# A change to a kernel

A Trainium2 kernel in Tile. Each change is traced through the code before it is run; then its result is given, and at the end why.

## The inputs

From the reference program:

~~~python
D_MODEL = 1024
BATCH = 1
SEQ = 256
DEPTH = 1
CHUNK = 64
N_META = 16
Q_BLOCK = 128
HEAD_DIM = 64
N_HEADS_FOX = 8
N_HEADS_SB = 8
WIDTH_FOX = N_HEADS_FOX * HEAD_DIM
WIDTH_SB = N_HEADS_SB * HEAD_DIM
D_FF = 2816
CONV_WIDTH = 3
EPS = 1e-6
SPLIT_SIZES = (WIDTH_FOX, WIDTH_FOX, WIDTH_FOX, N_HEADS_FOX,
               WIDTH_SB, WIDTH_SB, WIDTH_SB, D_MODEL, D_MODEL)
PROJ_WIDTH = sum(SPLIT_SIZES)
SPLIT_POINTS = tuple(sum(SPLIT_SIZES[:i + 1]) for i in range(len(SPLIT_SIZES) - 1))
PLE_DIM = 256
N_DIFF_HEADS = 8
DIFF_HEAD_DIM = 64
DIFF_V_DIM = 2 * DIFF_HEAD_DIM
N_RET_HEADS = 4
RET_KEY_DIM = 128
RET_VAL_DIM = 2 * RET_KEY_DIM
D_FF_2 = 4 * D_MODEL
RET_CHUNK = 128
DIFF_QK_W = N_DIFF_HEADS * 2 * DIFF_HEAD_DIM
DIFF_V_W = N_DIFF_HEADS * DIFF_V_DIM
RET_QK_W = N_RET_HEADS * RET_KEY_DIM
RET_V_W = N_RET_HEADS * RET_VAL_DIM
D_IN = sum(IN_SPLITS)
_drawn_inputs = setup_inputs
def setup_inputs(seed=0):
    out = dict(first_inputs(seed))
    for name, value in second_inputs(seed + 1).items():
        if name != "x":
            out[name + "_2"] = value
    return out
def setup_inputs(seed=0):
    import zlib
    import numpy as np
    out = dict(_drawn_inputs(seed))
    spreads = {}
    factors = {'conv_b': 3.039,
     'g_mix_2': 5.298,
     'lam_q1_2': 200.0,
     'lam_k1_2': 5.993,
     'lam_q2_2': 40.84,
     'lam_k2_2': 23.877,
     'g_diff_sub_2': 190.3,
     'g_ret_sub_2': 37.996,
     'g_mlp_2': 13.837,
     'g_ple_2': 200.0,
     'w_ple_gate_2': 31.568,
     'p_2': 8.0,
     'w_ple_2': 8.0}
    for name, (base, spread) in spreads.items():
        noise = np.random.default_rng([zlib.crc32(name.encode()), seed]).standard_normal(out[name].shape)
        drawn = base * np.exp(spread * noise) if base else spread * noise
        out[name] = __import__('jax').numpy.asarray(drawn.astype(out[name].dtype))
    for name, factor in factors.items():
        out[name] = (out[name] * factor).astype(out[name].dtype)
    return out
~~~

## The kernel

This version passes the check below. Parts that the changes do not touch are left out, as marked.

~~~python
from contextlib import ExitStack
import numpy as np
import concourse.bass as bass
import concourse.bass_isa as bass_isa
import concourse.tile as tile
from concourse import mybir
from concourse._compat import with_exitstack
F32 = mybir.dt.float32
F32R = mybir.dt.float32r
BF16 = mybir.dt.bfloat16
AF = mybir.ActivationFunctionType
ALU = mybir.AluOpType
AX = mybir.AxisListType
PSUM = bass.MemoryType.PSUM
P = 128
D = 1024
KD = D // P
L1 = 272
T0 = 14
NQ = L1 - T0
N2 = 256
FF1 = 2816
KF1 = FF1 // P
FF2 = 4096
KF2 = FF2 // P
EPS = 1e-6
NEG = -1.0e30
# ... lines 28 to 35 stand in the diff
def f32(ap):
    return ap.bitcast(F32)
class Weights:
    def __init__(self, nc, raw, hi, lo, plan):
        self.nc, self.rawp, self.hip, self.lop = nc, raw, hi, lo
        self.plan = plan
        self.raw, self.parts = {}, {}
        self.loaded = 0
        self.units = 0
        self.todo = []
        self.at = 0
    def load(self, upto):
        while self.loaded < min(upto, 2 * len(self.plan)):
            i, half = divmod(self.loaded, 2)
            src, nk, ncol = self.plan[i]
            k0, k1 = (nk // 2, nk) if half else (0, nk // 2)
            t = self.rawp.tile([P, SLAB // 2], F32, tag="raw", name="raw")
            v = t[:, :(k1 - k0) * ncol].rearrange("p (k c) -> p k c", k=k1 - k0)
            self.nc.sync.dma_start(v, src[k0 * P:k1 * P, :].rearrange("(k p) c -> p k c", p=P))
            self.raw[self.loaded] = t
            self.loaded += 1
    def split_unit(self):
        i, half = divmod(self.units, 2)
        if i >= len(self.plan):
            return
        _, nk, ncol = self.plan[i]
# ... lines 62 to 64 left out
        hi, lo = self.parts[i]
# ... lines 66 to 72 left out
    def finish(self):
        for lo, w, hi in self.todo:
            self.nc.vector.tensor_tensor(lo, w, f32(hi), ALU.subtract)
        self.todo = []
# ... lines 77 to 83 stand in the diff
        self.finish()
    def next(self):
        i = self.at
        while self.units < 2 * (i + 1):
            self.split_unit()
            self.finish()
        self.at = i + 1
        _, nk, ncol = self.plan[i]
        hi, lo = self.parts.pop(i)
        return (hi[:, :nk * ncol].rearrange("p (k c) -> p k c", k=nk),
# ... lines 94 to 108 stand in the diff
        for g in gens:
            try:
                next(g)
                keep.append(g)
            except StopIteration:
                pass
        return keep
    def evac(self):
# ... lines 117 to 134 stand in the diff
    def drain(self):
        while self.queue or self.active:
            self.tick()
@with_exitstack
# ... lines 139 to 142 left out
):
    nc = tc.nc
    ctx.enter_context(tc.manual_schedule())
    cp = ctx.enter_context(tc.tile_pool(name="const", bufs=1))
    up = ctx.enter_context(tc.tile_pool(name="act", bufs=1))
    rawp = ctx.enter_context(tc.tile_pool(name="rawp", bufs=RAW))
    hip = ctx.enter_context(tc.tile_pool(name="hip", bufs=3))
    lop = ctx.enter_context(tc.tile_pool(name="lop", bufs=3))
    tp = ctx.enter_context(tc.tile_pool(name="tmp", bufs=2))
    sp = ctx.enter_context(tc.tile_pool(name="small", bufs=2))
    mmp = ctx.enter_context(tc.tile_pool(name="mm", bufs=4, space=PSUM))
    atp = ctx.enter_context(tc.tile_pool(name="at", bufs=4, space=PSUM))
    V, A, T, G = nc.vector, nc.scalar, nc.tensor, nc.gpsimd
    w_in, w_in_2 = w_in[0], w_in_2[0]
    plan = []
    def cols(w, c0, n, k0=0, nk=KD):
        plan.append((w[k0 * P:(k0 + nk) * P, c0:c0 + n], nk, n))
    def all_cols(w, c0, width, step=256, nk=KD):
        for c in range(c0, c0 + width, step):
# ... lines 162 to 169 stand in the diff
    all_cols(w_in, 3080, 2048)
    all_cols(w_o_fox[0], 0, D, 512, 4)
    all_cols(w_o_sb[0], 0, D, 512, 4)
    all_cols(w_out[0], 0, D)
    all_cols(w_ple[0], 0, D, 1024, 2)
    for i in range(FF1 // 256):
        cols(w_up[0], i * 256, 256)
        cols(w_up[0], FF1 + i * 256, 256)
# ... lines 178 to 184 stand in the diff
    all_cols(w_ff1[0], 0, FF2)
    for c in range(0, D, 256):
        for k in range(0, KF2, 8):
            cols(w_ff2[0], c, 256, k)
    all_cols(w_ple_gate[0], 0, D)
    ws = Weights(nc, rawp, hip, lop, plan)
    side = Side()
    def unit(tag, dtype=F32, shape=(P, KD, N2)):
        return up.tile(list(shape), dtype, tag=tag, name=tag)
    tab = cp.tile([P, 256], F32, name="tab")
    ident, ntri = tab[:, 0:128], tab[:, 128:256]
# ... lines 196 to 212 stand in the diff
        G.dma_start(grow[r0:r0 + n, 1, :], ap.rearrange("(k p) -> k p", p=P))
    for a in range(2):
        G.dma_start(grow[44 * a:44 * a + 44, 2, :], conv_w[0, a].rearrange("(k p) -> k p", p=P))
    G.dma_start(grow[0:44, 3, :], conv_w[0, 2].rearrange("(k p) -> k p", p=P))
# ... lines 217 to 220 left out
    G.dma_start(dist, table[:, 1092:1476])
    bf = cp.tile([8, 1], F32, name="bf")
    G.dma_start(bf, b_forget.rearrange("a h -> h a"))
    lamv = cp.tile([1, 4, 64], F32, name="lamv")
# ... lines 225 to 239 stand in the diff
    u7 = unit("u7", shape=(P, 2048))
    vext2 = u7[0:16, 0:1024].rearrange("p (h c) -> p h c", h=8)
    vb = u7[:, 1024:2048].rearrange("p (k c) -> p k c", k=2)
    vb2 = misc[0:16, 512:1024]
# ... lines 244 to 247 left out
    def at():
        return bank(atp, "at")
    def mm():
        return bank(mmp, "mm")
    def mul(o, a, b):
        V.tensor_tensor(o, a, b, ALU.mult)
    def add(o, a, b):
        V.tensor_tensor(o, a, b, ALU.add)
    def stt(o, a, s, b, op0=ALU.mult, op1=ALU.mult):
        V.scalar_tensor_tensor(out=o, in0=a, scalar=s, in1=b, op0=op0, op1=op1)
    def split(hi, lo, src):
        A.activation(hi, src, AF.Copy)
        V.tensor_tensor(lo, src, f32(hi), ALU.subtract)
    def split_gain(hi, lo, src, g):
        A.activation(hi, src, AF.Identity, scale=g)
        stt(lo, src, g, f32(hi), ALU.mult, ALU.subtract)
    def mm3(ps, sh, sl, mh, ml, first, last):
        T.matmul(ps, sh, mh, start=first, stop=False)
        T.matmul(ps, sh, ml, start=False, stop=False)
        T.matmul(ps, sl, mh, start=False, stop=last)
    def feat_tile(ps, W, c, m, X, k, kx, s0, n, first, last):
        mm3(ps[:m, :n], W[0][:, k, c:c + m], W[1][:, k, c:c + m],
            X[0](kx)[:, s0:s0 + n], X[1](kx)[:, s0:s0 + n], first, last)
    def chunks(hi, lo):
        return (lambda k: hi[:, k, :]), (lambda k: lo[:, k, :])
    def rstd_narrow(ss, rows, c, invn, cap=False):
# ... lines 274 to 278 left out
            keep = sp.tile([P, 16], F32, tag="nk", name="nk")[:rows, :c]
# ... lines 280 to 289 left out
        A.activation(y0, y0, AF.Exp, scale=-0.5)
        stt(t, y0, -0.5, y0)
        mul(t, t, v)
        stt(y, t, 1.5, y0, ALU.add, ALU.mult)
# ... lines 294 to 302 stand in the diff
                     start=True, stop=True)
    def tp_tile(tag, n):
        if tag == "acc":
            return tp.tile([P, NQ], F32, tag="acc", name="acc", bufs=2)[:, :n]
        if n <= L1:
            return tp.tile([P, L1], F32, tag="s", name=tag, bufs=8)[:, :n]
        return tp.tile([P, 418], F32, tag="b", name=tag, bufs=7)[:, :n]
    def period(gen=None):
        ws.start()
        side.evac()
        if gen is not None:
# ... lines 314 to 345 stand in the diff
                W = ws.next()
                nk = min(8, kall - k0)
                for t in range(2):
                    for k in range(nk):
                        feat_tile(pss[t], W, t * P, P, X, k, k0 + k, 0, n,
                                  k0 + k == 0, k0 + k == kall - 1)
                    period(evac(pss[t], 2 * g + t) if k0 + nk == kall else None)
    R = cp.tile([P, KD, NQ], F32, name="R")
# ... lines 354 to 370 stand in the diff
        junk = unit("u3", shape=(P, D))
        A.activation(junk, htok[:, 0, :], AF.Square, accum_out=ss0[:, 0:1])
        A.activation(junk, htok[:, 1, :], AF.Square, accum_out=ss0[:, 1:2])
        A.activation(junk[0:16], htok2[0:16, :], AF.Square, accum_out=ss0[0:16, 2:3])
        y = rstd_narrow(ss0, P, 3, 1.0 / D)
        yield
        ps = at()
        bcast(ps, y, TOK1)
        A.activation(rb, ps[:, :L1], AF.Copy)
        A.activation(rb8, ps[:, T0:L1], AF.Copy, scale=0.125)
# ... lines 381 to 383 left out
        ps = at()
# ... lines 385 to 388 left out
        V.tensor_scalar(out=gc[:, 40:41], in0=gc[:, 40:41], scalar1=1.0 - LAM_INIT, scalar2=None,
                        op0=ALU.mult)
        yield
    G_MIX, G_DIFF, G_RET, G_MLP, G_PLE, G_FIN = 32, 40, 41, 49, 57, 65
    CW, CB = (73, 117, 161), 205
    def g1(i):
        return gc[:, i:i + 1]
    u4 = unit("u4", shape=(P, KD, L1))
    u5 = unit("u5", shape=(P, KD, L1))
    qa, ka = u4[:, 0:4, 0:NQ], u4[:, 4:8, :]
    qb, kb = u5[:, 0:4, 0:NQ], u5[:, 4:8, :]
    rbq = rb[:, T0:L1]
    Oh = Ol = None
# ... lines 402 to 419 left out
    def ev_f(ps):
# ... lines 421 to 423 left out
        V.tensor_scalar(out=nx, in0=nx, scalar1=-1.0, scalar2=bf, op0=ALU.mult, op1=ALU.subtract)
        A.activation(t, nx, AF.Abs)
        A.activation(t, t, AF.Exp, scale=-1.0)
        A.activation(t, t, AF.Ln, bias=1.0)
        yield
        stt(nx, nx, 0.0, t, ALU.max, ALU.add)
        V.tensor_tensor_scan(out=t, data0=nx, data1=nx, initial=0.0, op0=ALU.add, op1=ALU.bypass)
# ... lines 431 to 436 left out
        V.tensor_copy(ccol[0:16, 2, :], pt[0:16, 16:24])
    def ev_k(k):
        def go(ps, c):
# ... lines 440 to 450 stand in the diff
        T.matmul(S[:, 0:418], identb, maskb[:, m, :], start=True, stop=False, skip_group_check=True)
        k, q = k[r:r + 64, c, :], q[r:r + 64, c, :]
        T.matmul(S[:, 0:258], k[:, 0:128], q, start=False, stop=False, skip_group_check=True)
        T.matmul(S[:, 258:402], k[:, 128:256], q[:, 114:258], start=False, stop=False,
                 skip_group_check=True)
        T.matmul(S[0:16, 402:418], k[:, 256:272], q[:, 242:258], start=False, stop=True,
                 skip_group_check=True)
    pair = {}
    def fox(h):
# ... lines 460 to 464 left out
        V.tensor_scalar(out=m, in0=S[:, 0:258], scalar1=ccol[:, 0, h:h + 1], scalar2=None, op0=ALU.add)
# ... lines 466 to 470 left out
        yield
        e = tp_tile("e", 418)
        stt(e[:, 0:258], S[:, 0:258], ccol[:, 0, h:h + 1], mx, ALU.add, ALU.subtract)
# ... lines 474 to 480 stand in the diff
        T.matmul(ps[:, 114:258], vext[:, 1, h, :], e[:, 258:402], start=False, stop=False,
                 skip_group_check=True)
        T.matmul(ps[:, 242:258], vext2[:, h, :], e[0:16, 402:418], start=False, stop=True,
                 skip_group_check=True)
# ... lines 485 to 496 left out
    def sbk(h):
        c, r = h // 2, 64 * (h % 2)
        S = at()
        scores(S, 1, kb, qb, c, r)
        yield
        a = tp_tile("e", 418)
# ... lines 503 to 511 stand in the diff
                     skip_group_check=True)
# ... lines 513 to 519 stand in the diff
        hs = slice(h * 64, h * 64 + 64)
        T.matmul(ps[r:r + 64, 0:258], vb[:, 0, hs], e[:, 0:258], start=True, stop=False,
                 skip_group_check=True)
        T.matmul(ps[r:r + 64, 114:258], vb[:, 1, hs], e[:, 258:402], start=False, stop=False,
                 skip_group_check=True)
        T.matmul(ps[r:r + 64, 242:258], vb2[:, hs], e[0:16, 402:418], start=False, stop=True,
                 skip_group_check=True)
        if r:
# ... lines 528 to 570 stand in the diff
    xh = unit("xh", F32R, (P, KD, L1))
    xl = unit("xl", F32R, (P, KD, L1))
    X1 = chunks(xh, xl)
    def ev_mix(ps, j):
        t = tp_tile("t", NQ)
        mul(t, ps[:, :NQ], gb[:, j, :])
        add(t, t, ga[:, j, :])
# ... lines 578 to 602 stand in the diff
            ps = at()
            for t in range(2):
# ... lines 605 to 663 stand in the diff
    conv = {}
    def ev_conv(ps, j):
        g, i = divmod(j, 2)
# ... lines 667 to 679 left out
            return
        yield
        mul(t, t, conv.pop(f))
# ... lines 683 to 696 stand in the diff
    rbk = up.tile([P, N2], F32, tag="rbC", name="rbk")
    nlam = cp.tile([P, 1], F32, name="nlam")
    q2 = unit("u0")
    k2 = unit("u1")
    va = unit("u2", shape=(P, 2, D))
    u3 = unit("u3")
    qr, kr = u3[:, 0:4, :], u3[:, 4:8, :]
    vr = unit("u4", shape=(P, 2, D))
    yr = unit("u7")
    ya = None
    def lam_task():
# ... lines 708 to 710 left out
        V.tensor_reduce(out=s[:, 0:2], in_=t, axis=AX.X, op=ALU.add)
        A.activation(s[:, 0:2], s[:, 0:2], AF.Exp)
        V.tensor_tensor(s[:, 2:3], s[:, 1:2], s[:, 0:1], ALU.subtract)
        V.tensor_scalar(out=s[:, 3:4], in0=s[:, 2:3], scalar1=-LAM_INIT, scalar2=None, op0=ALU.add)
        yield
# ... lines 716 to 740 stand in the diff
        al = tp_tile("al", 384)
        A.activation(al, dist, AF.Copy, scale=float(2.0 ** -(h + 1)))
        S = [at(), at()]
# ... lines 744 to 760 left out
        V.reciprocal(rs, st[:, 4:8])
        V.tensor_scalar(out=rs[:, 2:4], in0=rs[:, 2:4], scalar1=nlam, scalar2=None, op0=ALU.mult)
        for t, (a, b) in enumerate(((0, 128), (128, 384))):
# ... lines 764 to 807 stand in the diff
        S = at()
        T.matmul(S[:, 0:256], kr[:, h, 0:128], qr[:, h, :], start=True, stop=True)
        T.matmul(S[:, 256:384], kr[:, h, 128:256], qr[:, h, 128:256], start=True, stop=True)
# ... lines 811 to 814 left out
        ps = at()
        for e in range(2):
            vs = slice(h * 256 + e * P, h * 256 + (e + 1) * P)
            o = e * 256
            T.matmul(ps[:, o:o + 256], vr[:, 0, vs], s[:, 0:256], start=True, stop=False,
                     skip_group_check=True)
            T.matmul(ps[:, o + 128:o + 256], vr[:, 1, vs], s[:, 256:384], start=False, stop=True,
                     skip_group_check=True)
        yield
        A.activation(yr[:, 2 * h:2 * h + 2, :].rearrange("p a c -> p (a c)"), ps, AF.Copy)
# ... lines 825 to 925 stand in the diff
        A.activation(t, ps[:, :N2], AF.Relu)
        hi, lo = gh[j // 8][:, j % 8, :], gl[j // 8][:, j % 8, :]
        mul(t, t, t)
# ... lines 929 to 951 stand in the diff
    def ev_ple_gate(ps, j):
        t = tp_tile("t", NQ)[:, :N2]
        r = Rx[:, j, :]
        mul(t, ps[:, :N2], rb5)
        A.activation(t, t, AF.Sigmoid)
        yield
# ... lines 958 to 977 stand in the diff
                        op0=ALU.mult)
        nc.sync.dma_start(out[0, i * P:(i + 1) * P, :], yo[:, i, :])
def _table():
# ... lines 981 to 1000 left out
def kernel(**inputs):
# ... lines 1002 to 1008 left out
    for name in _INS:
        a = np.ascontiguousarray(inputs[name])
        arrays[f"in_{name}_dram"] = a
        args.append(nc.dram_tensor(f"in_{name}_dram", a.shape, _mybir.dt.from_np(a.dtype), kind="ExternalInput").ap())
    for i, (shape, dtype) in enumerate(_OUTS):
        dt = _mybir.dt.from_np(np.dtype(dtype))
        args.append(nc.dram_tensor(f"out_{i}_dram", shape, dt, kind="ExternalOutput").ap())
# ... lines 1016 to 1019 left out
~~~

## The check

Each version is built for the chip and then run in the instruction-level simulator with its race detector on. The run must end, and the outputs must be finite and agree with the reference within bounds. A version can fail by a data race, a semaphore race, a deadlock, NaN or inf, wrong values, a read of memory that it has not written, or a refusal by the build. The simulator fills memory that was never written with NaN and refuses most reads of bytes that still belong to an earlier tile. Tile gives a tile its slot at its first write; tiles of one tag take their slots in the order in which the code first writes them, while other ready work may be reordered; a deadlock over slots is found when the kernel is built.

## Change 1, to the kernel above

~~~diff
--- before.py
+++ after.py
@@ -28,8 +28,10 @@
 BIG = 2.0 ** 120
 LAM_INIT = 0.2
 SLAB = 8 * 264
+EXP_LN = "natural_log_exp_and_others"
 AHEAD = 2
 RAW = 5
+WARM = 10
 TOK1 = ((0, 128), (128, 128), (256, 16))
 TOKQ = ((0, 86), (86, 86), (172, 86))
 TOK2 = ((0, 128), (128, 128))
@@ -77,7 +79,7 @@
         self.load(self.units + RAW)
     def start(self, n=None):
         lead = self.units - 2 * self.at
-        for _ in range(min(2 * AHEAD - lead, n or (2 if lead < 2 * AHEAD - 1 else 1))):
+        for _ in range(min(2 * AHEAD - lead, n or (2 if lead < 2 else 1))):
             self.split_unit()
     def pump(self, n=None):
         self.start(n)
@@ -94,15 +96,12 @@
                 lo[:, :nk * ncol].rearrange("p (k c) -> p k c", k=nk))
 class Side:
     def __init__(self):
-        self.evacs = []
-        self.first = []
-        self.active = []
-        self.queue = []
-        self.gap = 0
+        self.evacs, self.first = [], []
+        self.active, self.queue = [], []
         self.clock = 0
-        self.last = -99
-    def add(self, gen):
-        self.queue.append(gen)
+        self.due = 0
+    def add(self, gen, gap=2.0):
+        self.queue.append((gen, gap))
     @staticmethod
     def step(gens):
         keep = []
@@ -117,18 +116,16 @@
         self.first = self.step(self.first)
         keep = []
         for stage, g in sorted(self.evacs, key=lambda e: e[0]):
-            try:
-                next(g)
+            if self.step([g]):
                 keep.append((stage + 1, g))
-            except StopIteration:
-                pass
         self.evacs = keep
-    def tick(self, width=4, gap=2):
+    def tick(self):
         self.clock += 1
         self.active = self.step(self.active)
-        if self.queue and len(self.active) < width and self.clock - self.last >= gap:
-            self.last = self.clock
-            self.active += self.step([self.queue.pop(0)])
+        if self.queue and self.clock >= self.due:
+            g, gap = self.queue.pop(0)
+            self.due = max(self.due + gap, self.clock + gap - 0.75)
+            self.active += self.step([g])
     def flush(self):
         while self.evacs:
             self.evac()
@@ -162,8 +159,8 @@
             cols(w, c, step, 0, nk)
     cols(w_in, 1024, 256)
     cols(w_in, 1280, 264)
-    all_cols(w_in, 512, 512)
-    all_cols(w_in, 0, 512)
+    for c in (512, 0, 768, 256):
+        cols(w_in, c, 256)
     all_cols(w_in, 2056, 512)
     all_cols(w_in, 1544, 512)
     all_cols(w_in, 2568, 512)
@@ -178,7 +175,13 @@
     for c in range(0, D, 256):
         for k in range(0, KF1, 8):
             cols(w_down[0], c, 256, k, min(8, KF1 - k))
-    all_cols(w_in_2, 0, 8192)
+    cols(w_in_2, 0, 256)
+    cols(w_in_2, D, 256)
+    all_cols(w_in_2, 2 * D, D)
+    for c in range(256, D, 256):
+        cols(w_in_2, c, 256)
+        cols(w_in_2, D + c, 256)
+    all_cols(w_in_2, 3 * D, 5 * D)
     all_cols(w_br_diff[0], 0, D)
     all_cols(w_br_ret[0], 0, D)
     all_cols(w_out_2[0], 0, D)
@@ -196,17 +199,20 @@
     misc = unit("ple", shape=(P, 2048))
     grow = misc[:, 0:512].rearrange("p (a c) -> p a c", a=4)
     gc = cp.tile([P, 256], F32, name="gc")
-    nc.sync.dma_start(tab, table[:, 0:256])
-    nc.sync.dma_start(grow[0:32, 0, :], norm_gains[0].rearrange("a (k p) -> (a k) p", p=P))
-    ws.load(2)
     htok = unit("u0", shape=(P, 2, D))
     htok2 = unit("u1", shape=(P, D))
     x0 = x[0]
+    half = D // 2
     A.dma_start(htok[0:16, 0, :], meta)
-    A.dma_start(htok[16:128, 0, :], x0[0:112, :])
-    A.dma_start(htok[:, 1, :], x0[112:240, :])
+    nc.sync.dma_start(htok[16:128, 0, :half], x0[0:112, :half])
+    A.dma_start(htok[:, 1, :half], x0[112:240, :half])
+    nc.sync.dma_start(tab, table[:, 0:256])
     A.dma_start(htok2[0:16, :], x0[240:256, :])
+    nc.sync.dma_start(htok[16:128, 0, half:], x0[0:112, half:])
+    A.dma_start(htok[:, 1, half:], x0[112:240, half:])
+    nc.sync.dma_start(grow[0:32, 0, :], norm_gains[0].rearrange("a (k p) -> (a k) p", p=P))
     ws.load(RAW)
+    A.preload_act_table_set(EXP_LN)
     for r0, ap in ((0, g_mix[0]), (8, g_diff[0]), (9, g_ret[0].rearrange("h (a p) -> (h a p)", p=P)),
                    (17, g_mlp[0]), (25, g_ple[0]), (33, g_final)):
         n = ap.shape[0] // P
@@ -225,15 +231,9 @@
     for i, ap in enumerate((lam_q1, lam_q2, lam_k1, lam_k2)):
         G.dma_start(lamv[:, i, :], ap)
     ones = cp.tile([P, P], F32, name="ones")
-    V.memset(ones, 1.0)
     nones = cp.tile([P, P], F32, name="nones")
-    V.memset(nones, -1.0)
-    epsb = cp.tile([P, 1], F32, name="epsb")
-    V.memset(epsb, EPS)
     ss0 = cp.tile([P, 3], F32, name="ss0")
-    V.memset(ss0, 1.0)
     ccol = cp.tile([P, 3, 8], F32, name="ccol")
-    V.memset(ccol, 0.0)
     identb = cp.tile([P, P], BF16, name="identb")
     maskb = cp.tile([P, 2, 418], BF16, name="maskb")
     vext = unit("u6", shape=(P, 2, 8, P))
@@ -294,9 +294,20 @@
         if cap:
             mul(y, y, keep)
         return y
-    def col_sums(ps, sq, toks, first=True, last=True):
-        for i, (t0, n) in enumerate(toks):
-            T.matmul(ps[:n, i:i + 1], sq[:, t0:t0 + n], ones[:, 0:1], start=first, stop=last)
+    class Sums:
+        def __init__(self, toks, count=KD, new=None):
+            self.toks, self.left, self.ps, self.new = toks, count, None, new or at
+        def add(self, sq):
+            first = self.ps is None
+            if first:
+                self.ps = self.new()
+            self.left -= 1
+            for i, (t0, n) in enumerate(self.toks):
+                T.matmul(self.ps[:n, i:i + 1], sq[:, t0:t0 + n], ones[:, 0:1],
+                         start=first and i == 0, stop=self.left == 0, skip_group_check=True)
+        def rstd(self, invn=1.0 / D):
+            rows = max(n for _, n in self.toks)
+            return rstd_narrow(self.ps[:rows, :len(self.toks)], rows, len(self.toks), invn)
     def bcast(ps, y, toks):
         for i, (t0, n) in enumerate(toks):
             T.matmul(ps[:, t0:t0 + n], y[0:n, i:i + 1].to_broadcast([n, P]), ident[0:n, 0:n],
@@ -314,32 +325,55 @@
             side.evacs.append((0, gen))
         side.tick()
         ws.finish()
-    def tiles_of(n):
-        for _ in range(n):
+    def feat_tiles(slabs, X, s0, n):
+        for _ in range(slabs):
             W = ws.next()
             for c in range(0, W[0].shape[2] - W[0].shape[2] % P, P):
-                yield W, c
-    def linear(slabs, X, s0, n, nk, evac, wave=0, stats=None):
-        it = enumerate(tiles_of(slabs))
+                yield lambda ps, k, nk, W=W, c=c: feat_tile(
+                    ps, W, c, P, X, k, k, s0, n, k == 0, k == nk - 1)
+    def token_tiles(slabs, X):
+        for _ in range(slabs):
+            W = ws.next()
+            for t in range(2):
+                yield lambda ps, k, nk, W=W, ts=slice(t * P, (t + 1) * P): mm3(
+                    ps[:, 0:256], X[0](k)[:, ts], X[1](k)[:, ts], W[0][:, k, :], W[1][:, k, :],
+                    k == 0, k == nk - 1)
+    def linear(tiles, nk, evac, wave=0, make=None, sums=None, after=None, settle=9):
+        j = 0
         if wave:
-            side.flush()
-            got = [next(it) for _ in range(wave)]
+            for _ in range(settle):
+                if side.evacs:
+                    side.evac()
+            got = [next(tiles) for _ in range(wave)]
             pss = [mm() for _ in got]
-            for k in range(nk):
-                for ps, (j, (W, c)) in zip(pss, got):
-                    feat_tile(ps, W, c, P, X, k, k, s0, n, k == 0, k == nk - 1)
-            if stats is not None:
-                side.first = side.step([stats])
-            for ps, (j, _) in zip(pss, got):
+            sqs = []
+            for k in range(nk + 1):
+                if make is not None:
+                    sqs.append(make(k))
+                if k:
+                    for ps, f in zip(pss, got):
+                        f(ps, k - 1, nk)
+                    if sums is not None and k > 1:
+                        sums.add(sqs[k - 2])
+                if k == nk - 2:
+                    side.flush()
+            if sums is not None:
+                sums.add(sqs[nk - 1])
+            if after is not None:
+                side.first = side.step([after])
+            for ps in pss:
                 side.evacs.append((0, evac(ps, j)))
                 side.tick()
                 ws.pump()
-        for j, (W, c) in it:
+                j += 1
+        for f in tiles:
             ps = mm()
             for k in range(nk):
-                feat_tile(ps, W, c, P, X, k, k, s0, n, k == 0, k == nk - 1)
+                f(ps, k, nk)
             period(evac(ps, j))
+            j += 1
     def deep(groups, kall, X, n, evac):
+        side.flush()
         for g in range(groups):
             pss = [mm(), mm()]
             for k0 in range(0, kall, 8):
@@ -354,17 +388,39 @@
     xh = unit("xh", F32R, (P, KD, L1))
     xl = unit("xl", F32R, (P, KD, L1))
     X1 = chunks(xh, xl)
-    ps = at()
-    T.transpose(ps[:, 0:32], grow[0:32, 0, :], ident[0:32, 0:32])
-    A.activation(gc[:, 0:32], ps[:, 0:32], AF.Copy)
-    for k in range(KD):
+    zb = cp.tile([P, 512], BF16, name="zb")
+    V.memset(zb, 0.0)
+    ps = mm()
+    for _ in range(WARM):
+        T.matmul(ps, zb[:, 0:P], zb, start=True, stop=True)
+    V.memset(ones, 1.0)
+    V.memset(nones, -1.0)
+    V.memset(ss0, 1.0)
+    V.memset(ccol, 0.0)
+    gps = at()
+    T.transpose(gps[:, 0:32], grow[0:32, 0, :], ident[0:32, 0:32])
+    A.activation(gc[:, 0:32], gps[:, 0:32], AF.Copy)
+    def head_transpose(k):
         ps = at()
         ks = slice(k * P, (k + 1) * P)
         T.transpose(ps[:, 0:128], htok[:, 0, ks], ident)
         T.transpose(ps[:, 128:256], htok[:, 1, ks], ident)
         T.transpose(ps[:, 256:272], htok2[0:16, ks], ident[0:16, 0:16])
-        split_gain(xh[:, k, :], xl[:, k, :], ps[:, 0:L1], gc[:, k:k + 1])
-        A.activation(R[:, k, :], ps[:, T0:L1], AF.Copy)
+        return ps
+    heads = {}
+    def head_make(k):
+        if k == 0:
+            for i in range(3):
+                heads[i] = head_transpose(i)
+        if k + 3 < KD:
+            heads[k + 3] = head_transpose(k + 3)
+        if k < KD:
+            ps = heads.pop(k)
+            split_gain(xh[:, k, :], xl[:, k, :], ps[:, 0:L1], gc[:, k:k + 1])
+            A.activation(R[:, k, :], ps[:, T0:L1], AF.Copy)
+            if k in (0, 3, 5, 7):
+                ws.split_unit()
+                ws.finish()
     rb = up.tile([P, L1], F32, tag="rbA", name="rb")
     rb8 = up.tile([P, NQ], F32, tag="rbB", name="rb8")
     def first_stats():
@@ -440,11 +496,11 @@
             mul(k[:, c, :], ps[:, :L1], rb)
             yield
         return go
-    def ev_q(q, task):
+    def ev_q(q, task, gap):
         def go(ps, c):
             mul(q[:, c, :], ps[:, :NQ], rb8)
-            side.add(task(2 * c))
-            side.add(task(2 * c + 1))
+            side.add(task(2 * c), gap)
+            side.add(task(2 * c + 1), gap)
             yield
         return go
     def scores(S, m, k, q, c, r):
@@ -474,7 +530,6 @@
         stt(e[:, 258:402], S[:, 258:402], ccol[:, 1, h:h + 1], mx[:, 114:258], ALU.add, ALU.subtract)
         stt(e[:, 402:418], S[:, 402:418], ccol[:, 2, h:h + 1], mx[:, 242:258], ALU.add, ALU.subtract)
         A.activation(e, e, AF.Exp)
-        yield
         ps = at()
         T.matmul(ps[:, 0:258], vext[:, 0, h, :], e[:, 0:258], start=True, stop=False,
                  skip_group_check=True)
@@ -503,9 +558,7 @@
         A.activation(a, S[:, 0:418], AF.Abs)
         A.activation(a, a, AF.Exp, scale=-1.0)
         A.activation(a, a, AF.Ln, bias=1.0)
-        yield
         stt(a, S[:, 0:418], 0.0, a, ALU.max, ALU.add)
-        yield
         for o0, o1, l, i0 in ((0, 258, ntri, 0), (258, 402, ntri, 258), (402, 418, ntri, 402),
                               (114, 258, nones, 258), (242, 258, nones, 402), (386, 402, nones, 402)):
             T.matmul(S[:, o0:o1], l, a[:, i0:i0 + o1 - o0], start=False, stop=True,
@@ -513,7 +566,6 @@
         yield
         e = tp_tile("p", 418)
         A.activation(e, S[:, 0:418], AF.Exp)
-        yield
         if r == 0:
             pair["s"] = at()
         ps = pair["s"]
@@ -528,43 +580,56 @@
             yield
             split(Oh[:, 4 + c, :], Ol[:, 4 + c, :], ps[:, 0:258])
     def va_phase():
-        j = 0
+        W = None
         for i in range(2):
-            W = ws.next()
-            for c in range(0, 256, P):
-                ps = mm()
-                for k in range(KD):
-                    feat_tile(ps, W, c, P, X1, k, k, 0, L1, k == 0, k == KD - 1)
-                if j == 0:
-                    side.first = side.step([first_stats()])
-                    side.evacs.append((0, ev_v(ps, j, True)))
-                    side.add(set_up())
-                    ws.pump()
-                else:
-                    period(ev_v(ps, j, True))
-                j += 1
+            units = ws.units
+            W = W2 = None
+            if i == 0:
+                pss = [mm(), mm()]
+                for k in range(KD + 1):
+                    head_make(k)
+                    if k == 0:
+                        W = ws.next()
+                    if k:
+                        for c in range(2):
+                            feat_tile(pss[c], W, c * P, P, X1, k - 1, k - 1, 0, L1, k == 1, k == KD)
+                side.first = side.step([first_stats()])
+                side.add(set_up())
+                for c in range(2):
+                    side.evacs.append((0, ev_v(pss[c], c, True)))
+            else:
+                W = ws.next()
+                for c in range(2):
+                    ps = mm()
+                    for k in range(KD):
+                        feat_tile(ps, W, c * P, P, X1, k, k, 0, L1, k == 0, k == KD - 1)
+                    period(ev_v(ps, 2 + c, True))
         ps = mm()
         for k in range(KD):
             feat_tile(ps, W, 256, 8, X1, k, k, 0, L1, k == 0, k == KD - 1)
         period(ev_f(ps))
+    def at_offset(evac, j0):
+        return lambda ps, j: evac(ps, j + j0)
     va_phase()
-    linear(2, X1, 0, L1, KD, ev_k(ka))
     Oh = unit("u2", F32R, (P, KD, NQ))
     Ol = unit("u3", F32R, (P, KD, NQ))
-    linear(2, X1, T0, NQ, KD, ev_q(qa, fox))
-    linear(2, X1, 0, L1, KD, ev_k(kb))
-    linear(2, X1, T0, NQ, KD, ev_q(qb, sbk))
-    linear(2, X1, 0, L1, KD, lambda ps, c: ev_v(ps, c, False))
+    for i in (0, 2):
+        linear(feat_tiles(1, X1, 0, L1), KD, at_offset(ev_k(ka), i))
+        linear(feat_tiles(1, X1, T0, NQ), KD, at_offset(ev_q(qa, fox, 2.0), i))
+    linear(feat_tiles(2, X1, 0, L1), KD, ev_k(kb))
+    linear(feat_tiles(2, X1, T0, NQ), KD, ev_q(qb, sbk, 1.5))
+    linear(feat_tiles(2, X1, 0, L1), KD, lambda ps, c: ev_v(ps, c, False))
     ga = unit("u0", shape=(P, KD, NQ))
     gb = unit("u1", shape=(P, KD, NQ))
     def ev_gate(ps, j):
         mul((ga if j < 8 else gb)[:, j % 8, :], ps[:, :NQ], rbq)
         yield
-    linear(8, X1, T0, NQ, KD, ev_gate)
+    linear(feat_tiles(8, X1, T0, NQ), KD, ev_gate)
     side.flush()
     side.drain()
     A.activation(ga, ga, AF.Sigmoid)
     A.activation(gb, gb, AF.Sigmoid)
+    A.preload_act_table_set(EXP_LN)
     def ev_fox(ps, j):
         mul(ga[:, j, :], ps[:, :NQ], ga[:, j, :])
         yield
@@ -578,25 +643,21 @@
         A.activation(xh[:, j, 0:NQ], t, AF.Copy)
         yield
         V.tensor_tensor(xl[:, j, 0:NQ], t, f32(xh[:, j, 0:NQ]), ALU.subtract)
-    linear(2, chunks(Oh, Ol), 0, NQ, 4, ev_fox)
-    linear(2, (lambda k: Oh[:, 4 + k, :], lambda k: Ol[:, 4 + k, :]), 0, NQ, 4, ev_mix)
+    OB = (lambda k: Oh[:, 4 + k, :]), (lambda k: Ol[:, 4 + k, :])
+    linear(feat_tiles(2, chunks(Oh, Ol), 0, NQ), 4, ev_fox)
+    linear(feat_tiles(2, OB, 0, NQ), 4, ev_mix)
     ptok = unit("u4", shape=(P, 2, 256))
     G.dma_start(ptok, p_2[0, 0].rearrange("(t p) c -> p t c", p=P))
     ph = unit("u5", F32R, (P, 2, N2))
     pl = unit("u6", F32R, (P, 2, N2))
     raw = unit("u7", shape=(P, KD, NQ))
-    accs = {}
-    def ev_raw(n, key):
+    def ev_raw(n, sums):
         def go(ps, j):
+            sq = tp_tile("sq", n)
+            A.activation(sq, ps[:, :n], AF.Square)
             A.activation(raw[:, j, 0:n], ps[:, :n], AF.Copy)
-            if j == 0:
-                accs[key] = tp_tile("acc", NQ)
-                A.activation(accs[key][:, :n], ps[:, :n], AF.Square)
-            else:
-                sq = tp_tile("sq", NQ)
-                A.activation(sq[:, :n], ps[:, :n], AF.Square)
-                add(accs[key][:, :n], accs[key][:, :n], sq[:, :n])
-            yield
+            yield
+            sums.add(sq)
         return go
     def p_prep():
         for k in range(2):
@@ -605,59 +666,66 @@
                 T.transpose(ps[:, t * P:(t + 1) * P], ptok[:, t, k * P:(k + 1) * P], ident)
             yield
             split(ph[:, k, :], pl[:, k, :], ps[:, 0:N2])
-    side.flush()
     side.add(p_prep())
-    linear(4, X1, 0, NQ, KD, ev_raw(NQ, "m"), wave=3)
-    side.flush()
-    def narrow(acc, toks, invn=1.0 / D):
-        ps = at()
-        col_sums(ps, acc, toks)
-        rows = max(n for _, n in toks)
-        return rstd_narrow(ps[:rows, :len(toks)], rows, len(toks), invn)
+    sm = Sums(TOKQ)
+    linear(feat_tiles(4, X1, 0, NQ), KD, ev_raw(NQ, sm), wave=3)
+    side.drain()
     ple = unit("ple")
-    def ev_ple(ps, j):
-        A.activation(ple[:, j, :], ps[:, :N2], AF.Copy)
-        yield
-    def residual(acc, toks, off, n, gout, gnext, key):
+    def residual(sums, toks, off, n, gout, gnext, fill=None):
         ws.pump(4)
-        y = narrow(acc, toks)
-        side.drain()
-        if key == "h1":
-            linear(1, chunks(ph, pl), 0, N2, 2, ev_ple)
+        side.evac()
+        if fill is not None:
+            fill(1)
+        side.flush()
+        y = sums.rstd()
+        if fill is not None:
+            fill(3)
         pb = at()
         bcast(pb, y, toks)
+        if fill is not None:
+            fill(4)
         hi = unit("xh", F32R, (P, KD, L1))
         lo = unit("xl", F32R, (P, KD, L1))
-        acc = accs[key] = tp_tile("acc", n)
         late = []
-        for k in range(KD + 1):
+        def make(k):
+            sq = None
             if k < KD:
                 t = tp_tile("t", n)
                 r = R[:, k, off:off + n]
                 stt(t, raw[:, k, 0:n], g1(gout + k), pb[:, :n])
                 add(r, r, t)
                 A.activation(hi[:, k, 0:n], r, AF.Identity, scale=g1(gnext + k))
-                sq = tp_tile("sq", n) if k else acc
+                sq = tp_tile("sq", n)
                 A.activation(sq, r, AF.Square)
-            for f in late:
-                f()
-            late = []
+            if late:
+                late.pop()()
             if k < KD:
-                late.append(lambda k=k, r=r: stt(lo[:, k, 0:n], r, g1(gnext + k), f32(hi[:, k, 0:n]),
-                                                 ALU.mult, ALU.subtract))
-                if k:
-                    late.append(lambda sq=sq: add(acc, acc, sq))
-        return chunks(hi, lo)
-    def next_rstd(key, toks, n, dst, box):
-        y = narrow(accs[key][:, :n], toks)
-        box["y"] = y
+                late.append(lambda: stt(lo[:, k, 0:n], r, g1(gnext + k), f32(hi[:, k, 0:n]),
+                                        ALU.mult, ALU.subtract))
+            return sq
+        return chunks(hi, lo), make
+    def next_rstd(sums, n, dst, box):
+        y = box["y"] = sums.rstd()
         yield
         ps = at()
-        bcast(ps, y, toks)
+        bcast(ps, y, sums.toks)
         for d, s in dst:
             A.activation(d, ps[:, :n], AF.Copy, scale=s)
+    def ple_filler():
+        W = ws.next()
+        X = chunks(ph, pl)
+        done = []
+        def fill(n):
+            for _ in range(n):
+                j = len(done)
+                done.append(j)
+                ps = mm()
+                for k in range(2):
+                    feat_tile(ps, W, j * P, P, X, k, k, 0, N2, k == 0, k == 1)
+                A.activation(ple[:, j, :], ps[:, :N2], AF.Copy)
+        return fill
     box = {}
-    X2 = residual(accs["m"], TOKQ, 0, NQ, 8, 16, "h1")
+    X2, make = residual(sm, TOKQ, 0, NQ, 8, 16, ple_filler())
     fh = [unit(f"u{i}", F32R) for i in range(3)]
     fl = [unit(f"u{i + 3}", F32R) for i in range(3)]
     rb2 = up.tile([P, NQ], F32, tag="rbC", name="rb2")
@@ -683,14 +751,15 @@
         A.activation(fh[f // 8][:, f % 8, :], t, AF.Copy)
         yield
         V.tensor_tensor(fl[f // 8][:, f % 8, :], t, f32(fh[f // 8][:, f % 8, :]), ALU.subtract)
-    linear(KF1, X2, 0, NQ, KD, ev_conv, wave=3,
-           stats=next_rstd("h1", TOKQ, NQ, [(rb2, 1.0)], box))
-    side.flush()
+    s1 = Sums(TOKQ)
+    linear(feat_tiles(KF1, X2, 0, NQ), KD, ev_conv, wave=3, make=make, sums=s1,
+           after=next_rstd(s1, NQ, [(rb2, 1.0)], box))
     raw = unit("u7", shape=(P, KD, NQ))
+    sf = Sums(TOK2)
     deep(4, KF1, (lambda k: fh[k // 8][:, k % 8, :], lambda k: fl[k // 8][:, k % 8, :]), N2,
-         ev_raw(N2, "f"))
-    side.flush()
-    X3 = residual(accs["f"], TOK2, 2, N2, 24, G_MIX, "x1")
+         ev_raw(N2, sf))
+    A.preload_act_table_set(EXP_LN)
+    X3, make = residual(sf, TOK2, 2, N2, 24, G_MIX)
     Rx = R[:, :, 2:258]
     rb3 = up.tile([P, N2], F32, tag="rbA", name="rb3")
     rbn = up.tile([P, N2], F32, tag="rbB", name="rbn")
@@ -716,25 +785,20 @@
         ps = at()
         T.matmul(ps[:, 0:1], ones[0:1, :], s[0:1, 3:4], start=True, stop=True)
         V.tensor_copy(nlam, ps[:, 0:1])
-    def ev_to(dst, scale, task=None, every=1):
+    def ev_to(dst, scale, j0=0, task=None):
         def go(ps, j):
-            mul(dst[:, j, :], ps[:, :N2], scale)
+            mul(dst[:, j0 + j, :], ps[:, :N2], scale)
             if task is not None:
-                side.add(task(j))
+                side.add(task(j0 + j), 3.0)
             yield
         return go
-    def tokens(slabs, X, dst, col):
-        def ev(ps, c, t):
-            A.activation(dst[:, t, c:c + 256], ps[:, 0:256], AF.Identity, scale=col[:, t:t + 1])
-            yield
-        for i in range(slabs):
-            W = ws.next()
-            for t in range(2):
-                ps = mm()
-                for k in range(KD):
-                    a, b = X[0](k)[:, t * P:(t + 1) * P], X[1](k)[:, t * P:(t + 1) * P]
-                    mm3(ps[:, 0:256], a, b, W[0][:, k, :], W[1][:, k, :], k == 0, k == KD - 1)
-                period(ev(ps, i * 256, t))
+    def ev_tokens(dst):
+        def go(ps, j):
+            c, t = divmod(j, 2)
+            A.activation(dst[:, t, c * 256:(c + 1) * 256], ps[:, 0:256], AF.Identity,
+                         scale=r3[:, t:t + 1])
+            yield
+        return go
     ssd = cp.tile([P, 16], F32, name="ssd")
     ssr = cp.tile([P, 8], F32, name="ssr")
     def diff(h):
@@ -764,44 +828,60 @@
             V.tensor_scalar(out=nl[1][:, a:b], in0=nl[1][:, a:b], scalar1=rs[:, 2 + t:3 + t],
                             scalar2=None, op0=ALU.mult)
             stt(nl[0][:, a:b], nl[0][:, a:b], rs[:, t:t + 1], nl[1][:, a:b], ALU.mult, ALU.add)
-        yield
         pt = at()
         for i in range(3):
             T.transpose(pt[:, i * P:(i + 1) * P], nl[0][:, i * P:(i + 1) * P], ident)
+        yield
         aT = tp_tile("aT", 384)
         A.activation(aT, pt[:, 0:384], AF.Copy)
-        yield
         ps = at()
         hs = slice(h * P, (h + 1) * P)
         T.matmul(ps[:, 0:256], va[:, 0, hs], aT[:, 0:256], start=True, stop=False,
                  skip_group_check=True)
         T.matmul(ps[:, 128:256], va[:, 1, hs], aT[:, 256:384], start=False, stop=True,
                  skip_group_check=True)
+        yield
         A.activation(ya[:, h, :], ps[:, 0:256], AF.Copy)
-        sq = tp_tile("sq", NQ)[:, :N2]
+        sq = tp_tile("sq", N2)
         V.tensor_scalar(out=sq, in0=ps[:, 0:256], scalar1=-2.0 ** 64, scalar2=2.0 ** 64, op0=ALU.max,
                         op1=ALU.min)
         A.activation(sq, sq, AF.Square, scale=2.0 ** -4)
-        yield
-        ps = at()
-        col_sums(ps, sq, TOK2)
-        V.tensor_copy(ssd[:, 2 * h:2 * h + 2], ps[:, 0:2])
+        s = Sums(TOK2, 1)
+        s.add(sq)
+        yield
+        V.tensor_copy(ssd[:, 2 * h:2 * h + 2], s.ps[:, 0:2])
     def diff_norm():
-        yield
-        yield
-        yield
-        yield
-        yield
-        yield
         y = rstd_narrow(ssd, P, 16, 2.0, cap=True)
         yield
         for h in range(8):
             ps = at()
             bcast(ps, y[:, 2 * h:2 * h + 2], TOK2)
-            t = tp_tile("t", NQ)[:, :N2]
+            yield
+            t = tp_tile("t", N2)
             stt(t, ya[:, h, :], g1(G_DIFF), ps[:, 0:N2])
             split(yah[:, h, :], yal[:, h, :], t)
-            yield
+    def ret_norm():
+        for _ in range(3):
+            yield
+        y = rstd_narrow(ssr, P, 8, 1.0 / 256)
+        yield
+        for k in range(KD):
+            t = tp_tile("t", N2)
+            A.activation(t, gr[:, k, :], AF.Sigmoid)
+            mul(gr[:, k, :], gr[:, k, :], t)
+            if k % 2:
+                yield
+        A.activation(gate_a, gate_a, AF.Sigmoid)
+        for h in range(4):
+            ps = at()
+            bcast(ps, y[:, 2 * h:2 * h + 2], TOK2)
+            yield
+            for e in range(2):
+                k = 2 * h + e
+                t = tp_tile("t", N2)
+                stt(t, yr[:, k, :], g1(G_RET + k), ps[:, 0:N2])
+                mul(t, t, gr[:, k, :])
+                split(yrh[:, k, :], yrl[:, k, :], t)
     def ret(h):
         dec = tp_tile("dec", 384)
         G.dma_start(dec, table[:, 1476 + 384 * h:1860 + 384 * h])
@@ -825,101 +905,87 @@
         sq = [tp_tile("sq", N2), tp_tile("sq", N2)]
         A.activation(sq[0], ps[:, 0:256], AF.Square)
         A.activation(sq[1], ps[:, 256:512], AF.Square)
-        yield
-        ps = at()
-        for t, (t0, n) in enumerate(TOK2):
-            for e in range(2):
-                T.matmul(ps[:, t:t + 1], sq[e][:, t0:t0 + n], ones[:, 0:1],
-                         start=e == 0, stop=e == 1)
-        V.tensor_copy(ssr[:, 2 * h:2 * h + 2], ps[:, 0:2])
-    box = {}
+        s = Sums(TOK2, 2)
+        s.add(sq[0])
+        s.add(sq[1])
+        yield
+        V.tensor_copy(ssr[:, 2 * h:2 * h + 2], s.ps[:, 0:2])
     side.add(lam_task())
-    linear(4, X3, 0, N2, KD, ev_to(q2, rbn), wave=3,
-           stats=next_rstd("x1", TOK2, N2, [(rb3, 1.0), (rbn, -0.125),
-                                                     (rbk, 128.0 ** -0.5)], box))
-    linear(4, X3, 0, N2, KD, ev_to(k2, rb3))
+    sx = Sums(TOK2)
+    def ev_qk(ps, j):
+        return ev_to(q2 if j < 2 else k2, rbn if j < 2 else rb3)(ps, j % 2)
+    linear(feat_tiles(2, X3, 0, N2), KD, ev_qk, wave=3, make=make, sums=sx,
+           after=next_rstd(sx, N2, [(rb3, 1.0), (rbn, -0.125), (rbk, 128.0 ** -0.5)], box))
     r3 = cp.tile([P, 2], F32, name="r3")
     V.tensor_copy(r3, box["y"])
-    tokens(4, X3, va, r3)
+    linear(token_tiles(4, X3), KD, ev_tokens(va))
     side.flush()
     ya = unit("u5")
-    for h in range(8):
-        side.add(diff(h))
-    linear(2, X3, 0, N2, KD, ev_to(qr, rb3))
-    linear(2, X3, 0, N2, KD, ev_to(kr, rbk))
-    tokens(4, X3, vr, r3)
+    side.add(diff(0), 3.0)
+    side.add(diff(1), 3.0)
+    for j in (2, 4, 6):
+        linear(feat_tiles(1, X3, 0, N2), KD, ev_to(q2, rbn, j))
+        linear(feat_tiles(1, X3, 0, N2), KD, ev_to(k2, rb3, j, diff))
+    linear(feat_tiles(2, X3, 0, N2), KD, ev_to(qr, rb3))
+    linear(feat_tiles(2, X3, 0, N2), KD, ev_to(kr, rbk))
+    linear(token_tiles(4, X3), KD, ev_tokens(vr))
     side.flush()
     for h in range(4):
         side.add(ret(h))
-    while any(g.gi_code.co_name == "diff" for g in side.queue + side.active):
-        side.tick()
     gr = unit("u6")
+    linear(feat_tiles(4, X3, 0, N2), KD, ev_to(gr, rb3))
     yah = unit("u0", F32R)
     yal = unit("u1", F32R)
-    side.add(diff_norm())
-    linear(4, X3, 0, N2, KD, ev_to(gr, rb3))
     gate_a = unit("u2")
-    gate_r = unit("u4")
-    linear(4, X3, 0, N2, KD, ev_to(gate_a, rb3))
-    linear(4, X3, 0, N2, KD, ev_to(gate_r, rb3))
+    side.add(diff_norm(), 1.0)
+    yrh = unit("u3", F32R)
+    linear(feat_tiles(4, X3, 0, N2), KD, ev_to(gate_a, rb3))
     side.flush()
     side.drain()
-    ry = rstd_narrow(ssr, P, 8, 1.0 / 256)
-    A.activation(gate_a, gate_a, AF.Sigmoid)
-    sg = unit("u3")
-    A.activation(sg, gr, AF.Sigmoid)
-    A.activation(gate_r, gate_r, AF.Sigmoid)
-    mul(gr, gr, sg)
-    yrh = unit("xh", F32R, (P, KD, L1))
-    yrl = unit("xl", F32R, (P, KD, L1))
-    def ret_norm():
-        for h in range(4):
-            ps = at()
-            bcast(ps, ry[:, 2 * h:2 * h + 2], TOK2)
-            for e in range(2):
-                k = 2 * h + e
-                t = tp_tile("t", NQ)[:, :N2]
-                stt(t, yr[:, k, :], g1(G_RET + k), ps[:, 0:N2])
-                mul(t, t, gr[:, k, :])
-                split(yrh[:, k, 0:N2], yrl[:, k, 0:N2], t)
-            yield
+    yrl = unit("u5", F32R)
+    side.add(ret_norm(), 1.0)
+    gate_r = unit("u4")
+    linear(feat_tiles(4, X3, 0, N2), KD, ev_to(gate_r, rb3))
+    side.flush()
     def ev_brd(ps, j):
         mul(gate_a[:, j, :], ps[:, :N2], gate_a[:, j, :])
         yield
-    side.add(ret_norm())
-    linear(4, chunks(yah, yal), 0, N2, KD, ev_brd)
+    linear(feat_tiles(4, chunks(yah, yal), 0, N2), KD, ev_brd)
     side.drain()
-    mh = unit("u5", F32R)
-    ml = unit("u7", F32R)
+    A.activation(gate_r, gate_r, AF.Sigmoid)
+    A.preload_act_table_set(EXP_LN)
+    mh = unit("xh", F32R, (P, KD, L1))
+    ml = unit("xl", F32R, (P, KD, L1))
     def ev_brr(ps, j):
         t = tp_tile("t", NQ)[:, :N2]
         mul(t, ps[:, :N2], gate_r[:, j, :])
         add(t, t, gate_a[:, j, :])
-        A.activation(mh[:, j, :], t, AF.Copy)
-        yield
-        V.tensor_tensor(ml[:, j, :], t, f32(mh[:, j, :]), ALU.subtract)
-    linear(4, chunks(yrh, yrl), 0, N2, KD, ev_brr)
+        A.activation(mh[:, j, 0:N2], t, AF.Copy)
+        yield
+        V.tensor_tensor(ml[:, j, 0:N2], t, f32(mh[:, j, 0:N2]), ALU.subtract)
+    linear(feat_tiles(4, chunks(yrh, yrl), 0, N2), KD, ev_brr)
     side.flush()
-    xh = unit("xh", F32R, (P, KD, L1))
-    xl = unit("xl", F32R, (P, KD, L1))
-    def square_sum(src, j, key):
-        if j == 0:
-            accs[key] = tp_tile("acc", NQ)
-            A.activation(accs[key][:, :N2], src, AF.Square)
-        else:
-            sq = tp_tile("sq", NQ)[:, :N2]
-            A.activation(sq, src, AF.Square)
-            add(accs[key][:, :N2], accs[key][:, :N2], sq)
-    def ev_x2(ps, j):
-        r = Rx[:, j, :]
-        add(r, ps[:, :N2], r)
-        split_gain(xh[:, j, 0:N2], xl[:, j, 0:N2], r, g1(G_MLP + j))
-        yield
-        square_sum(r, j, "x2")
-    linear(4, chunks(mh, ml), 0, N2, KD, ev_x2, wave=3)
-    side.flush()
-    gh = [unit(f"u{i}", F32R) for i in range(4)]
-    gl = [unit(f"u{i + 4}", F32R) for i in range(4)]
+    xh = unit("u3", F32R)
+    xl = unit("u5", F32R)
+    def ev_x(hi, lo, scale, gain, sums):
+        def go(ps, j):
+            r = Rx[:, j, :]
+            if scale is None:
+                add(r, ps[:, :N2], r)
+            else:
+                t = tp_tile("t", N2)
+                mul(t, ps[:, :N2], scale)
+                add(r, r, t)
+            split_gain(hi[:, j, :], lo[:, j, :], r, g1(gain + j))
+            sq = tp_tile("sq", N2)
+            A.activation(sq, r, AF.Square)
+            yield
+            sums.add(sq)
+        return go
+    s2 = Sums(TOK2)
+    linear(feat_tiles(4, chunks(mh, ml), 0, N2), KD, ev_x(xh, xl, None, G_MLP, s2), wave=3)
+    gh = [unit(f"u{i}", F32R) for i in (0, 1, 2, 4)]
+    gl = [unit(f"u{i}", F32R) for i in (6, 7)]
     rbs = up.tile([P, N2], F32, tag="rbA", name="rbs")
     def ev_ff1(ps, j):
         t = tp_tile("t", NQ)[:, :N2]
@@ -929,23 +995,20 @@
         A.activation(hi, t, AF.Copy)
         yield
         V.tensor_tensor(lo, t, f32(hi), ALU.subtract)
-    box = {}
-    linear(16, chunks(xh, xl), 0, N2, KD, ev_ff1, wave=3,
-           stats=next_rstd("x2", TOK2, N2, [(rbs, 1.0)], box))
+    side.evac()
+    gl += [unit(t, F32R, (P, KD, L1))[:, :, 0:N2] for t in ("xh", "xl")]
+    linear(feat_tiles(16, chunks(xh, xl), 0, N2), KD, ev_ff1, wave=3, settle=0)
     side.flush()
-    mul(rbs, rbs, rbs)
-    xh2 = unit("xh", F32R, (P, KD, L1))
-    xl2 = unit("xl", F32R, (P, KD, L1))
-    def ev_x3(ps, j):
-        t = tp_tile("t", NQ)[:, :N2]
-        r = Rx[:, j, :]
-        mul(t, ps[:, :N2], rbs)
-        add(r, r, t)
-        split_gain(xh2[:, j, 0:N2], xl2[:, j, 0:N2], r, g1(G_PLE + j))
-        yield
-        square_sum(r, j, "x3")
-    deep(4, KF2, (lambda k: gh[k // 8][:, k % 8, :], lambda k: gl[k // 8][:, k % 8, :]), N2, ev_x3)
-    side.flush()
+    def square_rb():
+        yield from next_rstd(s2, N2, [(rbs, 1.0)], box)
+        mul(rbs, rbs, rbs)
+    side.add(square_rb())
+    xh2 = unit("u3", F32R)
+    xl2 = unit("u5", F32R)
+    s3 = Sums(TOK2)
+    deep(4, KF2, (lambda k: gh[k // 8][:, k % 8, :], lambda k: gl[k // 8][:, k % 8, :]), N2,
+         ev_x(xh2, xl2, rbs, G_PLE, s3))
+    side.evac()
     rb5 = up.tile([P, N2], F32, tag="rbB", name="rb5")
     yo = unit("u0", shape=(P, 2, D))
     ob = []
@@ -958,20 +1021,22 @@
         mul(t, t, ple[:, j, :])
         add(r, r, t)
         A.activation(t, r, AF.Identity, scale=g1(G_FIN + j))
-        square_sum(r, j, "x4")
-        yield
+        sq = tp_tile("sq", N2)
+        A.activation(sq, r, AF.Square)
+        if j == 7:
+            A.preload_act_table_set(EXP_LN)
+        yield
+        s4.add(sq)
         if j % 4 == 0:
             ob.extend([at(), at()])
         for i in range(2):
             o = ob[2 * (j // 4) + i]
             T.transpose(o[:, (j % 4) * P:(j % 4 + 1) * P], t[:, i * P:(i + 1) * P], ident)
-    box = {}
-    linear(4, chunks(xh2, xl2), 0, N2, KD, ev_ple_gate, wave=3,
-           stats=next_rstd("x3", TOK2, N2, [(rb5, 1.0)], box))
+    s4 = Sums(TOK2, KD, mm)
+    linear(feat_tiles(4, chunks(xh2, xl2), 0, N2), KD, ev_ple_gate, wave=3, settle=0,
+           after=next_rstd(s3, N2, [(rb5, 1.0)], box))
     side.flush()
-    ps = mm()
-    col_sums(ps, accs["x4"][:, :N2], TOK2)
-    y = rstd_narrow(ps[:, 0:2], P, 2, 1.0 / D)
+    y = s4.rstd()
     for i in range(2):
         A.activation(yo[:, i, 0:512], ob[i], AF.Identity, scale=y[:, i:i + 1])
         V.tensor_scalar(out=yo[:, i, 512:1024], in0=ob[2 + i], scalar1=y[:, i:i + 1], scalar2=None,
~~~

### Trace

1. The hunks, in the diff's order.
   - Constants `EXP_LN`, `WARM`; the `Weights.start` rate.
   - `Side`: the queue holds (gen, gap), paced by `due`; the width cap goes.
   - Plan order for `w_in` and `w_in_2`.
   - Input DMAs by halves; memsets move; `epsb` goes.
   - `Sums` replaces `col_sums` and the "acc" sums: one `at` bank per sum.
   - `linear` takes tile closures, `make`, `sums`, `after`, `settle`.
   - Warm-up matmuls into an `mm` bank; head transposes pipelined, four `at` banks.
   - Yields removed in `fox`, `sbk`, moved in `diff`; q/k slabs interleaved.
   - `residual` returns `make`; `ple_filler` fills.
   - `ret_norm` takes in the rstd and the `gr` and `gate_a` sigmoids; tags u0 to u7, xh, xl reassigned at the tail.
   - `s4` in the `mm` pool.

2. Plan order. `for c in (512, 0, 768, 256)` gives k, q, k, q, consumed by the loop `for i in (0, 2)` as `ev_k`, `ev_q` with `at_offset` i. `fox(2*c)` needs `ka` chunk c: chunks 0,1 precede q 0,1, and 2,3 precede q 2,3. For `w_in_2`: q slab, k slab, four v slabs, then q,k three times. `ev_qk` sends j<2 to q2 and the rest to k2 with j%2; then `token_tiles(4)`; then j=2,4,6. These match.

3. `Sums` bits. First add: `start=first and i == 0`. With TOKQ, column 0 on 86 rows clears quadrants 0 to 2 of the bank; columns 1 and 2 cover the same rows with clear bits, so they overwrite, and later adds accumulate. The Trainium skill's PSUM page says `first_mm` clears the whole bank over the written quadrants, and a later matmul overwrites where the bit is clear. TOK2 fills 128 rows both times. `rstd` reads `ps[:86, :3]`, all written.

4. Add counts in `linear`. At k=2..8 `sums.add(sqs[k - 2])` takes sqs 0..6, then `sums.add(sqs[nk - 1])` takes sqs[7]: eight, with stop on the eighth. Evacuation-driven sums `sm`, `sf`, `s2`, `s3`, `s4` get eight tiles each.

5. `make` and `late`. Is `lo[k-1]` emitted before its matmul? `make(k)` pops the lambda of k-1, with that call's own k and r; the matmuls of k-1 follow. At k=8 `make` only pops. Closed.

6. Head banks. k=0 allocates heads 0,1,2, then 3: four `at` banks, `gps` already read. k=1 allocates head 4 after head 0's three reads are written; k=4 allocates head 7; k=5..7 none. At most four live, each reuse waiting on earlier code. `split_unit` at k=0, `ws.next()` makes units 2, then k=3,5,7 give 5, which opens part 2: three parts for `hip` bufs=3. Closed.

7. Slabs in a wave. Three tiles take slabs i and i+1. Three pumps add up to 2+1+1 units, parts i+2 and i+3. The slot of i is reused after all its reads; i+1 still serves tile four. Three parts live, which fits.

8. `settle=0` before `w_ff1`. After the out_2 loop, evacs hold gen6 (one step taken) and gen7 (none). `side.evac()` makes gen7 write `xh[:, 7]`; its `sums.add` comes at the flush when k == 6. The read of chunk 7 is at k=8. The `w_ple_gate` wave behaves alike: `s3`'s eighth add is in the flush, before `after` calls `rstd`.

9. `rbs`. Is it written before `ev_x` reads it? `square_rb` is queued, then `deep` runs six `period(None)` calls before the first evacuation is appended. Tick 1 runs rstd, tick 2 bcast, copy and square. Written in time.

10. `gate_a`. Does `ev_brd` read before the sigmoid? `ret_norm` starts at tick 1 of the gate_r linear, as the drain has passed `due`: steps 1-3 bare, 4 rstd, 5-8 the k pairs, 9 the sigmoid. Gate_r has eight ticks, so step 9 is the first tick of the brd linear. That period appends gen0 after its own `side.evac()`; gen0 runs in the second period. The sigmoid precedes it by one line of order. Closes tightly.

11. Removed wait for `diff`. Could `gate_a` (u2, where `va` lies) or `yah` (u0, where `q2` lies) be written before the last diff reads? Ticks: q/k loop 1-12, qr 13-16, kr 17-20, vr 21-28, gr 29-36, gate_a 37-44. Diffs pop at 1,4,7,10,13,16,19,22; rets at 29,31,33,35; `diff_norm` at 37. Diff 7 has until tick 37 for its handful of steps. Lines 744 to 760 are left out, but fifteen ticks cover far more than the printed yields. `gate_a`'s first write is at tick 38. `gate_r` (u4, `vr`) and `yrh` (u3, `kr`) are written after the drain.

12. `at` pressure without the width cap. Diffs start three apart: two S banks at the start, one or two later. `sbk` starts at 1,3,4,6: at most two S live plus the pair bank, since S is last read in step 3 before the next pair bank. The old pair is split at tick 6 ahead of the next pair's allocation, as active order shows. At the end `ob` takes four banks; `s3` and its bcast are already read, and `s4` sits in `mm`, leaving three there.

13. Tail tags. mh/ml take xh/xl after X3's last linear. xh/xl take u3/u5 after yrh/yrl are read. gh/gl take u0,u1,u2,u4,u6,u7,xh,xl, whose last readers (`yah`, `gate_a`, `gate_r`, `gr`, `yr`, `mh`) precede. xh2/xl2 reuse u3/u5 after ff1's matmuls. Closed.

14. Small items. `zb` is memset before use; its `mm` bank is never read. It adds 1 KiB while the two "acc" slots (2112 bytes) go. `epsb`: no printed line reads it; lines 274 to 289 are left out. `preload_act_table_set` is a builder call; the skill does not describe it.

15. Forecast: no fault follows from the printed lines. The riskiest access is `ev_brd`'s read of `gate_a`, closed by the append after `side.evac()` in `period`. Left over are the unseen `epsb` use and bank pressure in unseen lines. A pass is expected.

Verdict before the run: it passes the check (chance of passing: 80 in 100).

### Result

The version passed the check.

## Why change 1 passed

A near version deadlocked:

~~~text
DeadlockException: Deadlock detected!
Tile at_11170 (needed by I-11172, InstMatmult from kernel.py::1034) is waiting for a slot of tag 'at' (without tag= or offset=, a tile's tag is its name) of pool 'at' (bufs=4); all of that tag's slots are held by at_11082, at_11085, at_11086, at_11169.
If the tiles on a line above must be live at the same time, raise bufs= for their tag or give some of them another tag.
  line 1081, in kernel: with _tile.TileContext(nc) as tc:
~~~

From that version to this one:

~~~diff
--- before.py
+++ after.py
@@ -296,10 +296,10 @@
         return y
     class Sums:
-        def __init__(self, toks, count=KD):
-            self.toks, self.left, self.ps = toks, count, None
+        def __init__(self, toks, count=KD, new=None):
+            self.toks, self.left, self.ps, self.new = toks, count, None, new or at
         def add(self, sq):
             first = self.ps is None
             if first:
-                self.ps = at()
+                self.ps = self.new()
             self.left -= 1
             for i, (t0, n) in enumerate(self.toks):
@@ -1033,5 +1033,5 @@
             o = ob[2 * (j // 4) + i]
             T.transpose(o[:, (j % 4) * P:(j % 4 + 1) * P], t[:, i * P:(i + 1) * P], ident)
-    s4 = Sums(TOK2)
+    s4 = Sums(TOK2, KD, mm)
     linear(feat_tiles(4, chunks(xh2, xl2), 0, N2), KD, ev_ple_gate, wave=3, settle=0,
            after=next_rstd(s3, N2, [(rb5, 1.0)], box))
~~~

The place likeliest to break was the `at` pool in the final gate loop. `ev_ple_gate` runs `ob.extend([at(), at()])` at j = 0 and j = 4, so `ob` comes to hold all four slots. They are read only after `y = s4.rstd()`, and that needs all eight `s4.add(sq)`.

In the near version `s4 = Sums(TOK2)` drew its bank from `at` too, so five tiles needed the four slots. `s4.add(sq)` stands before `ob.extend`, so the holders are likely `at_11082` for `s4`, `at_11085` and `at_11086` for the first `ob` pair and `at_11169` for one of the second. The message names the waiter: `at_11170`, needed by an `InstMatmult` at the `T.transpose(o[...` line. The sum's bank could be freed only by `rstd`, which comes after that transpose; the first pair is freed only after `rstd` too.

`s4 = Sums(TOK2, KD, mm)` with `self.ps = self.new()` moves the sum to `mm`. Three of its four slots are left, enough for the three-tile wave and the later tiles. `s3`'s bank and its broadcast bank are read by `next_rstd` before the first `ob` pair.

The rule, that a tag's simultaneously live tiles may not exceed `bufs`, comes from the message.

On a chip. No chip run of this version is shown, and a pass in the simulator leaves that open.

The trace in hindsight. The forecast was right. Step 12 decided it: "`ob` takes four banks" and "`s4` sits in `mm`"; the trace then ranked `gate_a` as riskiest instead.

One false count, in step 12: "`sbk` starts at 1,3,4,6". When the last `fox` is popped at tick c, `due` becomes c + 1.25, so the first `sbk` starts at c + 2 and sets `due` to c + 2.75. Starts therefore run 1, 2, 4, 5, 7. The old pair's split then falls at tick 5, not "at tick 6", and the next pair bank at tick 6, so the bank claim survives.

Step 11 rested on left-out lines in `diff`, step 14 on left-out lines for `epsb`. The result settles both doubts for the simulator.

To carry over. When a running sum gets its own PSUM tile, count it with every tile of that tag that stays unread until the sum is finished, and compare the total with `bufs`.
